# A change to a kernel

A Trainium2 kernel in raw Bass. Each change is traced through the code before it is run; then its result is given, and at the end why.

## The inputs

From the reference program:

~~~python
D_MODEL = 1024
BATCH = 1
SEQ = 512
DEPTH = 2
GRID_W = 64
CTX_LEN = 256
NORM_EPS = 1e-6
HEAD_DIM = D_MODEL // 16
GLA_HEADS = 4
GLA_DV = HEAD_DIM
GLA_DK = HEAD_DIM // 2
GLA_GATE_RANK = 16
GLA_TAU = 16.0
GLA_CHUNK = 64
NAT_HEADS = 4
NAT_DH = HEAD_DIM
NAT_WIN_R = 8
NAT_WIN_C = 16
DIFF_HEADS = 4
DIFF_DH = HEAD_DIM
Q_BLOCK = 128
ROPE_BASE = 10000.0
PEER_HEADS = 8
PEER_NKEYS = 128
PEER_EXPERTS = PEER_NKEYS * PEER_NKEYS
PEER_QDIM = 128
PEER_HALF = PEER_QDIM // 2
PEER_TOPK = 16
PEER_TOKEN_BLOCK = 128
GLA_WIDTH = GLA_HEADS * GLA_DV
NAT_WIDTH = NAT_HEADS * NAT_DH
DIFF_WIDTH = DIFF_HEADS * 2 * DIFF_DH
MIX_WIDTH = GLA_WIDTH + NAT_WIDTH + DIFF_WIDTH
PROJ_SIZES = (GLA_HEADS * GLA_DK, GLA_HEADS * GLA_DK, GLA_WIDTH, GLA_WIDTH, GLA_GATE_RANK, GLA_GATE_RANK,
              NAT_WIDTH, NAT_WIDTH, NAT_WIDTH, DIFF_WIDTH, DIFF_WIDTH, DIFF_WIDTH)
PROJ_WIDTH = sum(PROJ_SIZES)
kernel_name = "hybrid_gla_natten_diffattn_peer_dit"
def setup_inputs(seed: int = 0) -> dict:
    key = jax.random.key(seed)
    ks = jax.random.split(key, 21)
    D = D_MODEL
    def nrm(k, shape, s):
        return jax.random.normal(k, shape, jnp.float32) * s
    return {
        "x": nrm(ks[0], (BATCH, SEQ, D), 1.0),
        "c": nrm(ks[1], (BATCH, D), 1.0),
        "ctx": nrm(ks[2], (BATCH, CTX_LEN, D), 1.0),
        "c_ctx": nrm(ks[3], (D,), 1.0),
        "ada_w": nrm(ks[4], (DEPTH, D, 6 * D), 0.5 * D ** -0.5),
        "ada_b": nrm(ks[5], (DEPTH, 6 * D), 0.01),
        "norm1_g": 1.0 + nrm(ks[6], (DEPTH, D), 0.02),
        "norm2_g": 1.0 + nrm(ks[7], (DEPTH, D), 0.02),
        "w_in": nrm(ks[8], (DEPTH, D, PROJ_WIDTH), D ** -0.5),
        "gla_gate_up": nrm(ks[9], (DEPTH, 2, GLA_GATE_RANK, GLA_HEADS * GLA_DK), GLA_GATE_RANK ** -0.5),
        "gla_gate_b": 1.0 + nrm(ks[10], (DEPTH, 2, GLA_HEADS * GLA_DK), 0.1),
        "gla_norm_g": 1.0 + nrm(ks[11], (DEPTH, GLA_WIDTH), 0.02),
        "nat_rpb": nrm(ks[12], (DEPTH, NAT_HEADS, 2 * NAT_WIN_R - 1, 2 * NAT_WIN_C - 1), 0.1),
        "diff_lambda": nrm(ks[13], (DEPTH, 4, DIFF_DH), 0.1),
        "diff_norm_g": 1.0 + nrm(ks[14], (DEPTH, DIFF_WIDTH), 0.02),
        "w_out": nrm(ks[15], (DEPTH, MIX_WIDTH, D), MIX_WIDTH ** -0.5),
        "peer_wq": nrm(ks[16], (DEPTH, D, PEER_HEADS * PEER_QDIM), D ** -0.5),
        "peer_subkeys": nrm(ks[17], (DEPTH, 2, PEER_NKEYS, PEER_HALF), PEER_HALF ** -0.5),
        "peer_u": nrm(ks[18], (DEPTH, PEER_EXPERTS, D), D ** -0.5),
        "peer_v": nrm(ks[19], (DEPTH, PEER_EXPERTS, D), PEER_HEADS ** -0.5),
        "final_g": 1.0 + nrm(ks[20], (D,), 0.02),
    }
def setup_inputs(seed=0):
    import zlib
    import numpy as np
    out = dict(_drawn_inputs(seed))
    spreads = {}
    factors = {'ada_b': 3.184,
     'norm1_g': 5.821,
     'norm2_g': 15.387,
     'gla_gate_b': 5.074,
     'gla_norm_g': 8.0,
     'nat_rpb': 8.0,
     'diff_lambda': 5.866,
     'diff_norm_g': 37.867,
     'final_g': 8.747}
    for name, (base, spread) in spreads.items():
        noise = np.random.default_rng([zlib.crc32(name.encode()), seed]).standard_normal(out[name].shape)
        drawn = base * np.exp(spread * noise) if base else spread * noise
        out[name] = jnp.asarray(drawn.astype(out[name].dtype))
    for name, factor in factors.items():
        out[name] = (out[name] * factor).astype(out[name].dtype)
    return out
~~~

## The kernel

This version passes the check below. Parts that the changes do not touch are left out, as marked.

~~~python
from contextlib import ExitStack
from math import exp as _exp
import numpy as np
import concourse.bass as bass
from concourse import mybir
ALU = mybir.AluOpType
ACT = mybir.ActivationFunctionType
F32 = mybir.dt.float32
U8 = mybir.dt.uint8
U32 = mybir.dt.uint32
AX_X = mybir.AxisListType.X
P = 128
D = 1024
KD = D // P
DEPTH = 2
SEQ, CTX = 512, 256
CT, LT = CTX // P, SEQ // P
NT = CT + LT
TOK = NT * P
GRID_W = 64
EPS = 1e-6
GQ, GK, GV, GR, GG = 0, 128, 256, 512, 768
NQ, NK, NV = 800, 1056, 1312
DQ, DK, DV = 1568, 2080, 2592
PROJ = 3104
HEADS = 4
PROJ_CHUNKS = [(GQ, 512, True), (GR, 288, True), (NQ, 256, False), (NK, 512, True),
               (DQ, 512, False), (DK, 512, True), (DV, 512, True)]
LEVELS = [64, 32, 16, 8, 4, 2, 1]
NLEV = len(LEVELS) + 1
TAU = 16.0
# ... lines 32 to 37 stand in the diff
    return 0.8 - 0.6 * _exp(-0.3 * l)
def shape_constants():
    t = np.arange(SEQ)
    inv = np.float32(10000.0) ** (-np.arange(16, dtype=np.float32) / np.float32(16))
    rope = np.zeros((SEQ, 2, 2, 2, 16), np.float32)
    for a, pos in enumerate((t // GRID_W, t % GRID_W)):
        ang = pos.astype(np.float32)[:, None] * inv[None, :].astype(np.float32)
        rope[:, 0, a, 0] = rope[:, 0, a, 1] = np.cos(ang)
        rope[:, 1, a, 0] = -np.sin(ang)
        rope[:, 1, a, 1] = np.sin(ang)
    j, i = np.arange(P)[:, None], np.arange(P)[None, :]
    levels = np.zeros((P, 2, NLEV, P), np.float32)
    for n, s in enumerate(LEVELS):
# ... lines 51 to 54 left out
    block = (np.arange(P)[:, None] // 32 == np.arange(256)[None, :] // 64).astype(np.float32)
    q, k = np.arange(P)[:, None] % GRID_W, np.arange(GRID_W)[None, :]
    start = np.clip(q - 8, 0, GRID_W - 16)
# ... lines 58 to 63 left out
class Stage:
    def __init__(self, nc, name):
        self.nc, self.name, self.sems, self.gathers, self.stack = nc, name, [], [], ExitStack()
    def sem(self, name):
        s = self.stack.enter_context(self.nc.semaphore(f"{self.name}_{name}"))
        self.sems.append(s)
        return s
    def sb(self, name, shape, dt=F32):
        return self.stack.enter_context(self.nc.sbuf_tensor(f"{self.name}_{name}", shape, dt))
    def ps(self, name, shape):
        return self.stack.enter_context(self.nc.psum_tensor(f"{self.name}_{name}", shape, F32))
# ... lines 75 to 80 left out
                def _(sp):
                    for s in self.sems:
                        sp.sem_clear(s)
                if self.gathers:
                    @block.gpsimd
                    def _(pool):
                        pool.dma_reset()
                        for s in self.gathers:
                            pool.sem_clear(s)
        self.stack.close()
def linker(eng, sem):
    count = [0]
    def link(ins):
        count[0] += 1
        ins.then_inc(sem, 1)
        eng.wait_ge(sem, count[0])
    return link
def load(eng, dst, src, sem):
    eng.dma_start(dst, src).then_inc(sem, 16)
def row_bcast(ap, n=P):
# ... lines 101 to 120 stand in the diff
                for k in range(2):
# ... lines 122 to 174 stand in the diff
    sc, sh, g, junk = rows_of[:, 0:2], rows_of[:, 2:4], rows_of[:, 4], rows_of[:, 5]
    stat = st.sb("stat", [P, 4, NT])
    own = H is None
    h = st.sb("h", [P, 2, D]) if own else H
    tr = st.ps("htr", [P, 2, 2, 512])
    rows, ssq, mean, root, inv = (st.sem(x) for x in ("mod_rows", "ssq", "mean", "root", "inv"))
    coef, hs, hb, trs, shifts = (st.sem(x) for x in ("coef", "hscaled", "h", "htr", "shifts"))
    ev0, ev1 = ht
    tiles = list(range(t0, NT))
    n = len(tiles)
    streams = [0, 1] if t0 < CT else [1]
    @block.sync
    def _(sp):
        sp.dma_start(g, row_bcast(gain)).then_inc(rows, 16)
        for s in streams:
            sp.dma_start(sc[:, s], row_bcast(mod_row(m, l, 1 - s, which + 1))).then_inc(rows, 16)
        for s in streams:
            sp.dma_start(sh[:, s], row_bcast(mod_row(m, l, 1 - s, which))).then_inc(shifts, 16)
    @block.scalar
    def _(act):
        for i, t in enumerate(tiles if squares else []):
            if i:
                act.wait_ge(ssq, i)
            nc.scalar.activation(junk, m.X[:, t], ACT.Square, accum_out=m.ssq[:, t:t + 1]).then_inc(ssq, 1)
        act.wait_ge(mean, 1)
        nc.scalar.activation(stat[:, 2, t0:NT], stat[:, 1, t0:NT], ACT.Sqrt).then_inc(root, 1)
        for i, t in enumerate(tiles):
            act.wait_ge(trs, i + 1)
            nc.scalar.activation(HT[:, 0:4, t * P:(t + 1) * P], tr[:, i % 2, 0].rearrange("p (k n) -> p k n", n=P),
                                 ACT.Copy).then_inc(ev0, 1)
    @block.vector
    def _(dve):
        def coefficients():
            dve.wait_ge(rows, 16 * (1 + len(streams)))
            for s in streams:
                nc.vector.scalar_tensor_tensor(out=sc[:, s], in0=sc[:, s], scalar=1.0, in1=g,
                                               op0=ALU.add, op1=ALU.mult).then_inc(coef, 1)
        if squares:
            coefficients()
            dve.wait_ge(ssq, n)
        nc.vector.tensor_scalar(stat[:, 1, t0:NT], m.ssq[:, t0:NT], 1.0 / D, EPS, ALU.mult, ALU.add).then_inc(mean, 1)
        dve.wait_ge(root, 1)
        nc.vector.reciprocal(stat[:, 3, t0:NT], stat[:, 2, t0:NT]).then_inc(inv, 1)
        if not squares:
# ... lines 219 to 221 left out
        def evacuate(i):
            t = tiles[i]
            dve.wait_ge(trs, i + 1)
            nc.vector.tensor_copy(HT[:, 4:8, t * P:(t + 1) * P],
                                  tr[:, i % 2, 1].rearrange("p (k n) -> p k n", n=P)).then_inc(ev1, 1)
        for i, t in enumerate(tiles):
            if own and i >= 2:
                dve.wait_ge(trs, i - 1)
            nc.vector.scalar_tensor_tensor(out=h[:, i % 2 if own else t], in0=m.X[:, t], scalar=stat[:, 3, t:t + 1],
                                           in1=sc[:, 0 if t < CT else 1], op0=ALU.mult, op1=ALU.mult).then_inc(hs, 1)
# ... lines 232 to 235 left out
    def _(pool):
        pool.wait_ge(shifts, 16 * len(streams))
        for i, t in enumerate(tiles):
            pool.wait_ge(hs, i + 1)
            b = i % 2 if own else t
            nc.gpsimd.tensor_tensor(h[:, b], h[:, b], sh[:, 0 if t < CT else 1], ALU.add).then_inc(hb, 1)
    @block.tensor
    def _(pe):
        for i, t in enumerate(tiles):
            pe.wait_ge(hb, i + 1)
            if i >= 2:
                pe.wait_ge(ev0, i - 1)
                pe.wait_ge(ev1, i - 1)
            for k in range(KD):
                mm = nc.tensor.transpose(tr[:, i % 2, k // 4, (k % 4) * P:(k % 4 + 1) * P],
                                         h[:, i % 2 if own else t, k * P:(k + 1) * P], m.ident)
            mm.then_inc(trs, 1)
            if after is not None:
# ... lines 254 to 266 stand in the diff
                c, t = work[i]
                wd = PROJ_CHUNKS[c][1]
                if i < NT:
                    pe.wait_ge(ht[0], t + 1)
                    pe.wait_ge(ht[1], t + 1)
                if i == 0 or work[i - 1][0] != c:
                    pe.wait_ge(ws[c % WR], 16 * (c // WR + 1))
                if i >= BANKS:
                    pe.wait_ge(ev, i - BANKS + 1)
                for k in range(KD):
                    mm = nc.tensor.matmul(acc[:, i % BANKS, 0:wd], HT[:, k, t * P:(t + 1) * P], w[:, c % WR, k, 0:wd],
# ... lines 278 to 286 stand in the diff
                    if c >= WR:
# ... lines 288 to 303 stand in the diff
        "peer_v", "final_g"]
def build(nc, a, out, stop=None, keep=None):
    m = Model()
    m.x, m.ctx = a["x"].rearrange("b t d -> (b t) d"), a["ctx"].rearrange("b t d -> (b t) d")
    m.c, m.c_ctx = a["c"].rearrange("b d -> (b d)"), a["c_ctx"]
    m.ada_w, m.ada_b, m.rpb, m.w_in = a["ada_w"], a["ada_b"], a["nat_rpb"], a["w_in"]
    m.c_small, m.c_rope, m.c_levels = a["small"], a["rope"], a["levels"]
    m.a = a
    m.mods = nc.dram_tensor("mods", (DEPTH, 2, 6 * D), F32, kind="Internal").ap()
    m.rpb_pad = nc.dram_tensor("rpb_pad", (DEPTH * HEADS * 15, GRID_W, P), F32, kind="Internal").ap()
    with ExitStack() as ctx:
        def sb(name, shape, dt=F32):
            return ctx.enter_context(nc.sbuf_tensor(name, shape, dt))
        m.X = sb("X", [P, NT, D])
        m.silu = sb("silu", [P, 2, KD])
# ... lines 319 to 324 stand in the diff
        m.iota = m.small[:, P + 256 + GRID_W:SMALL]
        m.ug = [ctx.enter_context(nc.semaphore(f"u_rows{i}")) for i in range(RING)]
        m.vg = [ctx.enter_context(nc.semaphore(f"v_rows{i}")) for i in range(RING)]
        setup(nc, m)
        for l in range(DEPTH):
            layer(nc, m, l, stop)
            if stop is not None:
                return
        finish(nc, m, out)
def layer(nc, m, l, stop):
    t0 = CT if l == DEPTH - 1 else 0
    with nc.sbuf_tensor(f"Y{l}", [P, NT, D], F32) as Y:
        with nc.sbuf_tensor(f"PR{l}", [P, NT, PROJ], F32) as PR:
            with nc.sbuf_tensor(f"HT{l}", [P, KD, TOK], F32) as HT:
                project(nc, m, l, HT, PR, Y)
# ... lines 340 to 354 left out
def bcast(ap, at, n):
    dims = [list(x) for x in ap.ap]
    return bass.AP(ap.tensor, ap.offset, dims[:at] + [[0, n]] + dims[at:])
def stretch(ap, n):
    dims = [list(x) for x in ap.ap]
    assert dims[-1][1] == 1
    return bass.AP(ap.tensor, ap.offset, dims[:-1] + [[0, n]])
def gla(nc, m, l, PR, Y):
    t0 = CT if l == DEPTH - 1 else 0
    n_out = NT - t0
    orders = [[0, 1, 2, 3, 4, 5], [1, 0, 5, 4, 3, 2]]
    with ExitStack() as ctx:
        def sb(name, shape):
            return ctx.enter_context(nc.sbuf_tensor(f"gla{l}_{name}", shape, F32))
        QT, KT = sb("QT", [P, TOK]), sb("KT", [P, TOK])
        B = sb("B", [P, 2, NT, P + 1])
        QW = sb("QW", [P, 2, TOK])
        S = sb("S", [P, 2, NT, 256])
        gla_gates(nc, m, l, PR, QT, KT, B, QW, S, orders)
        gla_scores(nc, m, l, t0, PR, Y, QT, KT, B, QW, S, orders)
def gla_gates(nc, m, l, PR, QT, KT, B, QW, S, orders):
    with Stage(nc, f"gates{l}") as st:
# ... lines 377 to 382 left out
        tr = st.ps("tr", [P, 2, 512])
        Z = st.ps("Z", [P, 2, 1024])
        acc = st.ps("acc", [P, 2, 512])
        small, btr, bready, trs, qk, evq, evk, evg, zs = (st.sem(x) for x in (
            "small", "btr", "bready", "trs", "qk", "evq", "evk", "evg", "zs"))
        lns, expd, expw, gs, minz, kw, ktr, kn, us, upd, chain, aux, args = (st.sem(x) for x in (
            "lns", "expd", "expw", "gs", "minz", "kw", "ktr", "kn", "us", "upd", "chain", "aux", "args"))
        zbs = st.sem("zbs")
        steps = [(d, n) for n in range(NT - 1) for d in range(2)]
        with nc.Block() as block:
            @block.sync
            def _(sp):
                sp.dma_start(up[:], m.a["gla_gate_up"][l].rearrange("d r c -> r d c")).then_inc(small, 16)
                sp.dma_start(brow[:], m.a["gla_gate_b"][l]).then_inc(small, 16)
            @block.tensor
            def _(pe):
                pe.wait_ge(small, 32)
                nc.tensor.transpose(acc[:, 0, 0:2], brow[:], m.small[0:2, 0:2]).then_inc(btr, 1)
                for t in range(NT):
# ... lines 402 to 407 left out
                    for d in range(2):
                        mm = nc.tensor.transpose(tr[0:16, t % 2, (2 + d) * P:(3 + d) * P],
                                                 PR[:, t, GG + 16 * d:GG + 16 * d + 16], m.ident)
                    mm.then_inc(trs, 1)
# ... lines 412 to 423 left out
                for i, (d, n) in enumerate(steps):
# ... lines 425 to 430 left out
                    nc.tensor.matmul(acc[:, i % 2, 0:256], KN[:, d, t], PR[:, t, GV:GV + 256],
                                     start=True, stop=True).then_inc(upd, 1)
            @block.scalar
            def _(act):
# ... lines 435 to 447 left out
                for d in range(2):
                    act.wait_ge(args, d + 1)
                    first, second = B[:, d, :, 1 - d:P + 1 - d], a[:, d].rearrange("p (t s) -> p t s", s=P)
                    e3, g3 = (x[:, d].rearrange("p (t s) -> p t s", s=P) for x in (e, g))
                    nc.scalar.activation(e3, first, ACT.Exp, scale=1.0 / TAU).then_inc(expw, 1)
                    nc.scalar.activation(g3, second, ACT.Exp, scale=1.0 / TAU).then_inc(expw, 1)
                    nc.scalar.activation(tot[:, d], B[:, d, :, P], ACT.Exp, scale=1.0 / TAU).then_inc(expd, 1)
                for i, (d, n) in enumerate(steps):
# ... lines 456 to 458 left out
            def _(dve):
# ... lines 460 to 464 left out
                nc.vector.tensor_copy(bcol[:], acc[:, 0, 0:2]).then_inc(bready, 1)
# ... lines 466 to 471 left out
                for d in range(2):
                    dve.wait_ge(zs, d + 1)
                    nc.vector.tensor_scalar(g[:, d], Z[:, d, 0:TOK], bcol[:, d:d + 1], None, ALU.add).then_inc(zbs, 1)
# ... lines 475 to 493 left out
                for i, (d, n) in enumerate(steps):
                    t = orders[d][n]
                    dve.wait_ge(upd, i + 1)
                    nc.vector.tensor_tensor(U[:, d], acc[:, i % 2, 0:256], m.block, ALU.mult).then_inc(us, 1)
# ... lines 498 to 500 left out
def gla_scores(nc, m, l, t0, PR, Y, QT, KT, B, QW, S, orders):
    tiles = [(d, t) for d in range(2) for t in range(t0, NT)]
    n_dir = NT - t0
    BANKS = 6
    POOL_HEADS = 2
    with Stage(nc, f"glascore{l}") as st:
# ... lines 507 to 510 left out
        A = st.sb("A", [P, 2, HEADS, P])
        sc = st.ps("sc", [P, BANKS, 512])
        O = st.ps("O", [P, 2, 512])
        qown, loaded = st.sem("qown"), st.sem("loaded")
        masked, zeroed, subs, absd, decays, khat, qhat, qdiag, scs, cps, outs, ev0, ev1 = (st.sem(x) for x in (
            "masks", "zeroed", "subs", "absd", "decays", "khat", "qhat", "qdiag", "scores", "copies", "outs", "ev0", "ev1"))
        head_rows = [slice(32 * h, 32 * h + 32) for h in range(HEADS)]
        with nc.Block() as block:
            @block.sync
            def _(sp):
                for d in range(2):
                    if d:
                        sp.wait_ge(masked, d)
                    sp.dma_start(levels[:], m.c_levels.rearrange("p (d n i) -> p d n i", d=2, n=NLEV)[:, d]).then_inc(loaded, 16)
# ... lines 525 to 557 left out
            def _(pool):
                nc.gpsimd.memset(Q[:], 0.0).then_inc(zeroed, 1)
                pool.wait_ge(zeroed, 1)
                for n, (d, t) in enumerate(tiles):
                    pool.wait_ge(decays, n + 1)
                    if n >= 2:
                        pool.wait_ge(scs, NLEV * (n - 1))
                    for h, rows in enumerate(head_rows[:POOL_HEADS]):
                        if n or h:
                            pool.wait_ge(qhat, POOL_HEADS * n + h)
                        nc.gpsimd.tensor_tensor(Q[rows, n % 2, 0:NLEV - 1, h], K[rows, n % 3],
                                                bcast(QT[rows, t * P:(t + 1) * P], 1, NLEV - 1), ALU.mult).then_inc(qhat, 1)
                    pool.wait_ge(qown, n + 1)
                    pool.wait_ge(qhat, POOL_HEADS * (n + 1))
                    nc.gpsimd.tensor_tensor(K[:, n % 3], K[:, n % 3], bcast(KT[:, t * P:(t + 1) * P], 1, NLEV - 1),
                                            ALU.mult).then_inc(khat, 1)
            @block.tensor
            def _(pe):
                def output(n):
# ... lines 577 to 582 left out
                    for h in range(HEADS):
                        mm = nc.tensor.matmul(O[:, n % 2, 64 * h:64 * h + 64], A[:, n % 2, h], PR[:, t, GV + 64 * h:GV + 64 * h + 64],
                                              start=False, stop=h == HEADS - 1, skip_group_check=True)
                    mm.then_inc(outs, 1)
                for n, (d, t) in enumerate(tiles):
                    pe.wait_ge(khat, n + 1)
                    pe.wait_ge(qdiag, n + 1)
                    for lv in range(NLEV):
                        k = n * NLEV + lv
                        if k >= BANKS:
                            pe.wait_ge(cps, k - BANKS + 1)
                        keys = K[:, n % 3, lv] if lv < NLEV - 1 else KT[:, t * P:(t + 1) * P]
                        nc.tensor.matmul(sc[:, k % BANKS], keys, Q[:, n % 2, lv].rearrange("p h i -> p (h i)"),
# ... lines 596 to 600 left out
            def _(dve):
# ... lines 602 to 610 left out
                def queries(n):
# ... lines 612 to 615 left out
                    for h in range(POOL_HEADS, HEADS):
                        rows = head_rows[h]
                        ins = nc.vector.tensor_tensor(Q[rows, n % 2, 0:NLEV - 1, h], K[rows, n % 3],
                                                      bcast(QT[rows, t * P:(t + 1) * P], 1, NLEV - 1), ALU.mult)
                    ins.then_inc(qown, 1)
                def evacuate(n):
                    d, t = tiles[n]
                    if d == 1:
# ... lines 624 to 626 left out
                        nc.vector.tensor_tensor(Y[:, t, 0:256], Y[:, t, 0:256], O[:, n % 2, 0:256], ALU.add).then_inc(ev1, 1)
# ... lines 628 to 632 left out
                for n, (d, t) in enumerate(tiles):
                    if n >= 2:
                        dve.wait_ge(outs, n - 1)
                    for lv in range(NLEV):
                        k = n * NLEV + lv
                        dve.wait_ge(scs, k + 1)
                        src = sc[:, k % BANKS].rearrange("p (h i) -> p h i", h=HEADS)
                        mask = bcast(masks[:, d, lv], 1, HEADS)
# ... lines 641 to 656 left out
def attention(nc, m, l, PR, Y, kind):
    diff = kind == "diff"
    maps = 2 if diff else 1
    last = l == DEPTH - 1
# ... lines 661 to 664 left out
    tq = CT if last else 0
    units = [(t, h) for t in range(tq, NT) for h in range(HEADS)]
    keys = [TOK if t >= CT else CTX for t, _ in units]
# ... lines 668 to 670 left out
    with Stage(nc, f"{kind}{l}") as st:
        QT, KT = st.sb("QT", [P, CQ, 2, TOK]), st.sb("KT", [P, CQ, TOK])
        E = st.sb("E", [P, 2, maps, TOK])
        AT = st.sb("AT", [P, 2, TOK])
        stat = st.sb("stat", [P, 3, 16])
        S = st.ps("S", [P, 2, 1024])
        tr = st.ps("tr", [P, 2, 512])
        O = st.ps("O", [P, 2, 512])
        names = ("prep", "evq", "evk", "scores", "negs", "exps", "sums", "chain", "probs", "trs", "eva", "evb", "outs",
                 "oev")
        prep, evq, evk, scores, negs, exps, sums, chain, probs, trs, eva, evb, outs, oev = (st.sem(x) for x in names)
        loads, zeroed = st.sem("loads"), st.sem("zeroed")
        if diff:
# ... lines 684 to 687 left out
            lams, lexp = st.sem("lams"), st.sem("lexp")
        else:
            bias = st.sb("bias", [P, HEADS, 16, GRID_W])
# ... lines 691 to 693 left out
            G_STEPS, SILU_AT, ROOT_AT = range(2, 9), 1, 6
            n_out = NT - tq
            g_gain, g_silu, g_sq = st.sb("ggain", [P, 256]), st.sb("gsilu", [P, NT, 256]), st.sb("gsq", [P, NT, 256])
            g_stat = st.sb("gstat", [P, 4, NT * HEADS])
            g_gains, g_silus, g_chain, g_mean, g_root = (st.sem(x) for x in ("ggains", "gsilus", "gchain", "gmean", "groot"))
            rotary, biases, biased, pchain = st.sem("rotary"), st.sem("biases"), st.sem("biased"), st.sem("pchain")
        with nc.Block() as block:
            @block.sync
            def _(sp):
                if diff:
                    sp.dma_start(lam[:].rearrange("p a b -> p (a b)"), row_bcast(
                        m.a["diff_lambda"][l:l + 1].rearrange("l a b -> l (a b)")[0])).then_inc(loads, 16)
# ... lines 706 to 711 stand in the diff
                        src = bass.AP(row.tensor, (l * HEADS + h) * 15 * GRID_W * P + GRID_W - 1, [[P - 1, GRID_W], [GRID_W * P, 15], [1, GRID_W]])
                        sp.dma_start(bias[GRID_W * half:GRID_W * half + GRID_W, h, half:half + 15], src).then_inc(biases, 16)
            @block.gpsimd
            def _(pool):
                if diff:
                    return
                link = linker(pool, pchain)
                pool.wait_ge(biases, 128)
                b = bias[:, :, 1:15]
                for h in range(HEADS):
                    nc.gpsimd.tensor_tensor(b[:, h], b[:, h], bcast(m.window, 1, 14), ALU.add).then_inc(biased, 1)
                pool.wait_ge(rotary, 16)
                for t in range(CT, NT):
                    cos = bcast(rope[:, t - CT, 0:64], 1, 8)
                    sin = rope[:, t - CT, 64:128].rearrange("p (a h f) -> p a h f", a=2, h=2)
                    for c0 in (DQ, DK):
# ... lines 728 to 730 left out
                        for half in range(2):
                            src = x.rearrange("p (g a h f) -> p g a h f", g=8, a=2, h=2)[:, :, :, 1 - half]
                            dst = r2[:].rearrange("p (g a h f) -> p g a h f", g=8, a=2, h=2)[:, :, :, half]
                            ins = nc.gpsimd.tensor_tensor(dst, src, bcast(sin[:, :, half], 1, 8), ALU.mult)
                        link(ins)
                        link(nc.gpsimd.tensor_tensor(x, r1[:], r2[:], ALU.add))
            @block.tensor
            def _(pe):
                for t in range(NT):
# ... lines 740 to 742 left out
                    for c in range(CQ):
                        mm = nc.tensor.transpose(S[:, t % 2, 512 + c * P:512 + (c + 1) * P], PR[:, t, k0 + c * P:k0 + (c + 1) * P], m.ident)
                    for c in range(CQ if t >= tq else 0):
                        mm = nc.tensor.transpose(S[:, t % 2, c * P:(c + 1) * P], PR[:, t, q0 + c * P:q0 + (c + 1) * P], m.ident)
                    mm.then_inc(prep, 1)
# ... lines 748 to 750 left out
                def score(u):
                    t, h = units[u]
                    for j in range(maps):
# ... lines 754 to 758 left out
                        for a, b in ((0, 512), (512, TOK)) if wide[u] else ((0, CTX),):
                            mm = nc.tensor.matmul(S[:, g % 2, a:b], q, KT[:, c, a:b], start=True, stop=True)
                        mm.then_inc(scores, 1)
                def output(u):
# ... lines 763 to 769 left out
                    for c in range(nk):
                        mm = nc.tensor.matmul(O[:, u % 2, 0:dv], AT[:, u % 2, c * P:(c + 1) * P],
                                              PR[:, c, v0 + h * dv:v0 + (h + 1) * dv], start=c == 0, stop=c == nk - 1)
                    mm.then_inc(outs, 1)
                score(0)
                for u, (t, h) in enumerate(units):
# ... lines 776 to 782 left out
                    for c in range(keys[u] // P):
                        mm = nc.tensor.transpose(tr[:, c // 4, (c % 4) * P:(c % 4 + 1) * P], E[:, u % 2, 0, c * P:(c + 1) * P], m.ident)
                    mm.then_inc(trs, 1)
# ... lines 786 to 789 left out
            def _(act):
                for t in range(NT):
# ... lines 792 to 795 left out
                    for half in range(2):
                        rows = slice(64 * half, 64 * half + 64)
                        ins = nc.scalar.activation(QT[rows, :, half, t * P:(t + 1) * P],
                                                   S[rows, t % 2, 0:CQ * P].rearrange("p (c n) -> p c n", n=P),
# ... lines 800 to 804 left out
                def exponentials(u):
# ... lines 806 to 809 left out
                    for j in range(maps):
# ... lines 811 to 813 left out
                        if diff or not wide[u]:
                            nc.scalar.activation(E[:, s, j, 0:nk], S[:, g % 2, 0:nk], ACT.Exp, bias=neg,
                                                 accum_out=stat[:, r, 4 + j:5 + j]).then_inc(exps, 1)
                        else:
                            nc.scalar.activation(E[:, s, 0, 0:CTX], S[:, g % 2, 0:CTX], ACT.Exp, bias=neg,
                                                 accum_out=stat[:, r, 4:5])
                            nc.scalar.activation(E[:, s, 0, CTX:TOK], SB[:, s], ACT.Exp, bias=neg,
                                                 accum_out=stat[:, r, 5:6]).then_inc(exps, 1)
                def final(u):
# ... lines 823 to 828 left out
                    nc.scalar.activation(sq[:, 0:dv], O[:, u % 2, 0:dv], ACT.Square, scale=factor,
                                         accum_out=rstat[:, 0, u:u + 1]).then_inc(oev, 1)
                exponentials(0)
                for u in range(N):
# ... lines 833 to 843 left out
                    if not diff and u == ROOT_AT:
                        act.wait_ge(g_mean, 1)
                        nc.scalar.activation(g_stat[:, 2, 0:n_out * HEADS], g_stat[:, 1, 0:n_out * HEADS], ACT.Sqrt).then_inc(g_root, 1)
# ... lines 847 to 850 left out
            def _(dve):
# ... lines 852 to 858 left out
                if diff:
# ... lines 860 to 862 left out
                    nc.vector.tensor_tensor_reduce(out=sq[:, 64:128], in0=lam[:, 2], in1=lam[:, 3], scale=1.0, scalar=0.0,
                                                   op0=ALU.mult, op1=ALU.add, accum_out=lamv[:, 1:2]).then_inc(lams, 1)
# ... lines 865 to 867 left out
                def maxima(u):
                    t, h = units[u]
                    s, r, nk = u % 2, u % 3, keys[u]
                    for j in range(maps):
# ... lines 872 to 877 left out
                        if u == first_wide:
                            dve.wait_ge(biased, HEADS)
                        first = 7 - 2 * (t - CT)
# ... lines 881 to 884 left out
                def combine(u):
# ... lines 886 to 889 left out
                    if diff:
# ... lines 891 to 893 left out
                        nc.vector.scalar_tensor_tensor(out=E[:, s, 0, 0:nk], in0=E[:, s, 1, 0:nk], scalar=stat[:, r, 10:11],
                                                       in1=E[:, s, 0, 0:nk], op0=ALU.mult, op1=ALU.add).then_inc(probs, 1)
# ... lines 896 to 906 left out
                def gla_output(step):
# ... lines 908 to 913 left out
                    elif step == 2:
                        nc.vector.tensor_scalar(g_stat[:, 1, 0:n], g_stat[:, 0, 0:n], 1.0 / 64, EPS, ALU.mult, ALU.add).then_inc(g_mean, 1)
# ... lines 916 to 949 left out
def out_project(nc, m, l, t0, Y):
# ... lines 951 to 953 left out
    with Stage(nc, f"out{l}") as st:
        w = st.sb("w", [P, KD, D])
        gate = st.sb("gate", [P, 2, D])
        YT = st.sb("YT", [P, KD, TOK])
        part = st.sb("part", [P, 2, 512])
        tr = st.ps("tr", [P, 2, 2, 512])
        acc = st.ps("acc", [P, 4, 512])
        gain, junk = st.sb("gain", [P, 512]), st.sb("junk", [P, D])
        squared = st.sem("squared")
        gains, means, roots, chain, normed = (st.sem(x) for x in ("gains", "means", "roots", "chain", "normed"))
        ws, gates, trs, ev0, ev1, prods, scaled, added = (st.sem(x) for x in (
            "w", "gates", "trs", "ev0", "ev1", "prods", "scaled", "added"))
        with nc.Block() as block:
            @block.sync
            def _(sp):
                sp.dma_start(gain[:], row_bcast(m.a["diff_norm_g"][l])).then_inc(gains, 16)
                sp.dma_start(w[:], m.a["w_out"][l].rearrange("(k p) n -> p k n", p=P)).then_inc(ws, 16)
                for s in range(2):
                    sp.dma_start(gate[:, s], row_bcast(mod_row(m, l, 1 - s, 2))).then_inc(gates, 16)
            @block.tensor
            def _(pe):
                for i, t in enumerate(tiles):
# ... lines 976 to 978 left out
                    for k in range(KD):
                        if k == KD // 2:
                            pe.wait_ge(normed, i + 1)
                        mm = nc.tensor.transpose(tr[:, i % 2, k // 4, (k % 4) * P:(k % 4 + 1) * P],
# ... lines 983 to 985 left out
                for i, t in enumerate(tiles):
                    pe.wait_ge(ev0, i + 1)
                    pe.wait_ge(ev1, i + 1)
                    for half in range(2):
# ... lines 990 to 992 left out
                        for k in range(KD):
                            mm = nc.tensor.matmul(acc[:, j % 4], YT[:, k, t * P:(t + 1) * P], w[:, k, half * 512:(half + 1) * 512],
# ... lines 995 to 997 left out
            def _(act):
                act.wait_ge(means, 1)
                nc.scalar.activation(rstat[:, 2, 0:n], rstat[:, 1, 0:n], ACT.Sqrt).then_inc(roots, 1)
                for i, t in enumerate(tiles):
                    act.wait_ge(trs, i + 1)
                    nc.scalar.activation(YT[:, 0:4, t * P:(t + 1) * P], tr[:, i % 2, 0].rearrange("p (k n) -> p k n", n=P),
                                         ACT.Copy).then_inc(ev0, 1)
                for i, t in enumerate(tiles):
                    act.wait_ge(added, 2 * i + 2)
                    if i:
                        act.wait_ge(squared, i)
                    nc.scalar.activation(junk[:], m.X[:, t], ACT.Square, accum_out=m.ssq[:, t:t + 1]).then_inc(squared, 1)
# ... lines 1010 to 1041 left out
            def _(pool):
                for i, t in enumerate(tiles):
                    for half in range(2):
                        j = 2 * i + half
                        x = m.X[:, t, half * 512:(half + 1) * 512]
                        pool.wait_ge(scaled, j + 1)
                        nc.gpsimd.tensor_tensor(x, x, part[:, j % 2], ALU.add).then_inc(added, 1)
def finish(nc, m, out):
    with Stage(nc, "finish") as st:
        g, junk, stat, y = st.sb("g", [P, D]), st.sb("junk", [P, D]), st.sb("stat", [P, 4, LT]), st.sb("y", [P, LT, D])
        rows, ssq, mean, root, inv, ys, stored = (st.sem(x) for x in ("rows", "ssq", "mean", "root", "inv", "y", "stored"))
        with nc.Block() as block:
            @block.sync
            def _(sp):
                sp.dma_start(g[:], row_bcast(m.a["final_g"])).then_inc(rows, 16)
                for t in range(LT):
                    sp.wait_ge(ys, t + 1)
                    sp.dma_start(out[0, t * P:(t + 1) * P], y[:, t]).then_inc(stored, 16)
                sp.wait_ge(stored, 16 * LT)
            @block.scalar
            def _(act):
                for t in range(LT):
                    if t:
                        act.wait_ge(ssq, t)
                    nc.scalar.activation(junk[:], m.X[:, CT + t], ACT.Square, accum_out=stat[:, 0, t:t + 1]).then_inc(ssq, 1)
                act.wait_ge(mean, 1)
                nc.scalar.activation(stat[:, 2], stat[:, 1], ACT.Sqrt).then_inc(root, 1)
            @block.vector
            def _(dve):
                dve.wait_ge(ssq, LT)
                nc.vector.tensor_scalar(stat[:, 1], stat[:, 0], 1.0 / D, EPS, ALU.mult, ALU.add).then_inc(mean, 1)
                dve.wait_ge(root, 1)
                nc.vector.reciprocal(stat[:, 3], stat[:, 2]).then_inc(inv, 1)
                dve.wait_ge(inv, 1)
                dve.wait_ge(rows, 16)
                for t in range(LT):
                    nc.vector.scalar_tensor_tensor(out=y[:, t], in0=m.X[:, CT + t], scalar=stat[:, 3, t:t + 1], in1=g[:],
                                                   op0=ALU.mult, op1=ALU.mult).then_inc(ys, 1)
def peer(nc, m, l, t0):
    with ExitStack() as ctx:
        def sb(name, shape, dt=F32):
            return ctx.enter_context(nc.sbuf_tensor(f"peer{l}_{name}", shape, dt))
# ... lines 1084 to 1091 left out
        s.idxf, s.part, s.partf = sb("idxf", [P, 2, PH, TOPK]), sb("part", [P, 2, SLOTS], U32), sb("partf", [P, 2, SLOTS])
# ... lines 1093 to 1096 left out
        with nc.sbuf_tensor(f"H2T{l}", [P, KD, TOK], F32) as HT:
# ... lines 1098 to 1104 left out
            s.ada, s.rows = sb("ada", [P, KD, 256]), sb("adarows", [2, 512])
# ... lines 1106 to 1108 left out
    work = [(h, a, b) for a, b in spans for h in range(PH)]
# ... lines 1110 to 1113 left out
        rows = st.sb("rows", [NKEYS, 2, 64])
        scratch = st.sb("scratch", [P, 6, D])
        acc = st.ps("acc", [P, 2, 512])
        ps = st.ps("keys", [P, 2, 512])
        sems = search_sems(st)
        ws = [st.sem("w0"), st.sem("w1")]
        ht = st.sem("ht0"), st.sem("ht1")
# ... lines 1121 to 1124 left out
            def _(sp):
                sp.dma_start(rows[:], m.a["peer_subkeys"][l].rearrange("s n d -> n s d")).then_inc(keys, 16)
                for i in range(2):
                    sp.dma_start(w[:, :, 512 * i:512 * i + 512], m.a["peer_wq"][l].rearrange("(k p) n -> p k n", p=P)[
                        :, :, 512 * i:512 * i + 512]).then_inc(ws[i], 16)
# ... lines 1130 to 1150 left out
            def _(act):
                for i, (h, a, b) in enumerate(work):
                    act.wait_ge(prods, i + 1)
                    nc.scalar.activation(s.QT[:, h, a:b], acc[:, i % 2, 0:b - a], ACT.Copy).then_inc(sems.queries, 1)
                    if i == SOFT_AFTER:
                        softmax_exp(nc, act, s, sems, 0)
            @block.vector
            def _(dve):
                link = linker(dve, sems.chain)
                dve.wait_ge(trs, 1)
                nc.vector.tensor_copy(s.sub[:], ps[:, 0, 0:NKEYS]).then_inc(turned, 1)
                for h in range(PH):
                    search(nc, dve, link, s, sems, ps, h)
                select(nc, dve, link, s, sems, l, 0, 0)
# ... lines 1165 to 1231 left out
        st.sem(x) for x in ("queries", "keyed", "searched", "shifted", "soft", "chosen", "chain"))
    return sems
def peer_tiles(nc, m, l, t0, s):
# ... lines 1235 to 1240 left out
    CW = 256
# ... lines 1242 to 1247 left out
        acc = st.ps("acc", [P, 2, 2, 512])
        ps = st.ps("keys", [P, 2, 512])
        tr = st.ps("tr", [P, 512])
        mod = st.ps("mod", [P, 512])
        sems = search_sems(st)
        ug, vg = m.ug, m.vg
        st.gathers = ug + vg
# ... lines 1255 to 1257 left out
        adas, rows_in, modded, added, stored = (st.sem(x) for x in ("adas", "rowsin", "modded", "added", "stored"))
# ... lines 1259 to 1307 left out
            def _(act):
                act.wait_ge(zeroed, 1)
                for j in range(T + 1):
                    if j:
                        act.wait_ge(dots, SLOTS * j)
                        if j > 1:
                            act.wait_ge(weights, j - 1)
                        nc.scalar.activation(s.gelu[:], s.dots[:, (j - 1) % 2], ACT.Gelu_apprx_tanh).then_inc(gelus, 1)
                        act.wait_ge(wtr, j)
                        act.wait_ge(sums, GROUPS * (j - 1))
                        for g in range(GROUP):
                            place = bass.AP(s.spread[:].tensor, g * 32 * 32, [[P * 32, P], [33, 32]])
                            ins = nc.scalar.activation(place, tr[:, P + 32 * g:P + 32 * g + 32], ACT.Copy)
                        ins.then_inc(spread, 1)
                    if j + 1 < T:
                        softmax_exp(nc, act, s, sems, j)
# ... lines 1324 to 1420 left out
~~~

## The check

Each version is built for the chip and then run in the instruction-level simulator with its race detector on. The run must end, and the outputs must be finite and agree with the reference within bounds. A version can fail by a data race, a semaphore race, a deadlock, NaN or inf, wrong values, a read of memory that it has not written, or a refusal by the build. The simulator fills memory that was never written with NaN and refuses most reads of bytes that still belong to an earlier tile.

## Change 1, to the kernel above

~~~diff
--- before.py
+++ after.py
@@ -32,6 +32,7 @@
 PH, TOPK, NKEYS = 8, 16, 128
 SLOTS = PH * TOPK
 EXPERTS = NKEYS * NKEYS
+ADA_PART = 2048
 RING = 8
 NEG = -3.0e38
 def lam_init(l):
@@ -101,20 +102,33 @@
     return bass.AP(ap.tensor, ap.offset, [[0, n]] + [list(x) for x in ap.ap][-1:])
 class Model:
     pass
+def ada_strips(nc, m, acc, w, k):
+    for strip in range(4):
+        mm = nc.tensor.matmul(acc[32 * strip:32 * strip + 2], m.silu[:, :, k], w[:, 512 * strip:512 * strip + 512],
+                              start=k == 0, stop=k == KD - 1)
+    return mm
+def ada_bias(eng, m, rows, part, sem):
+    for strip in range(4):
+        b = m.ada_b[0:1, ADA_PART * part + 512 * strip:ADA_PART * part + 512 * strip + 512]
+        eng.dma_start(rows[32 * strip:32 * strip + 2], bass.AP(b.tensor, b.offset, [[0, 2], [1, 512]])).then_inc(sem, 16)
+def ada_store(eng, m, rows, part, sem):
+    for strip in range(4):
+        at = ADA_PART * part + 512 * strip
+        eng.dma_start(m.mods[0][:, at:at + 512], rows[32 * strip:32 * strip + 2]).then_inc(sem, 16)
 def setup(nc, m):
-    NC, RINGW = 12, 4
     with Stage(nc, "setup") as st:
-        w = st.sb("ada", [P, RINGW, KD, 512])
+        w = st.sb("ada", [P, KD, ADA_PART])
         cond = st.sb("cond", [2 * KD, P])
         silu_rows = st.sb("silurows", [2 * KD, P])
-        rows = st.sb("rows", [2, NC * 512])
-        pad = st.sb("pad", [DEPTH * HEADS * 15, P])
-        acc = st.ps("acc", [P, 4, 512])
+        rows = st.sb("rows", [P, 512])
+        junk = st.sb("junk", [P, D])
+        acc = st.ps("acc", [P, 512])
         tr = st.ps("tr", [P, 512])
-        consts, conds, biases, rpb = st.sem("consts"), st.sem("conds"), st.sem("biases"), st.sem("rpb")
-        ada = [st.sem(f"ada{i}") for i in range(RINGW)]
-        silu_ready, used, added = st.sem("silu"), st.sem("used"), st.sem("added")
-        stored, padded, silu_tr, silu_col, stream = (st.sem(x) for x in ("stored", "padded", "silutr", "silucol", "stream"))
+        consts, conds, biases = st.sem("consts"), st.sem("conds"), st.sem("biases")
+        ada = [st.sem(f"ada{i}") for i in range(KD)]
+        silu_ready, used, added, squared = st.sem("silu"), st.sem("used"), st.sem("added"), st.sem("squared")
+        stored, padded, silu_tr, silu_col = (st.sem(x) for x in ("stored", "padded", "silutr", "silucol"))
+        x_in, ctx_in = st.sem("xin"), st.sem("ctxin")
         with nc.Block() as block:
             @block.sync
             def _(sp):
@@ -122,53 +136,50 @@
                     sp.dma_start(cond[KD * k:KD * k + KD], (m.c if k == 0 else m.c_ctx).rearrange(
                         "(k p) -> k p", p=P)).then_inc(conds, 16)
                 sp.dma_start(m.small[:, :], m.c_small).then_inc(consts, 16)
-                for c in range(NC):
-                    if c >= RINGW:
-                        sp.wait_ge(used, c - RINGW + 1)
-                    sp.dma_start(w[:, c % RINGW], m.ada_w[0].rearrange("(k p) n -> p k n", p=P)[
-                        :, :, c * 512:(c + 1) * 512]).then_inc(ada[c % RINGW], 16)
-                sp.wait_ge(added, NC)
-                sp.dma_start(m.mods[0], rows[:]).then_inc(stored, 16)
-                sp.wait_ge(stored, 16)
+                for k in range(KD):
+                    sp.dma_start(w[:, k], m.ada_w[0, k * P:(k + 1) * P, 0:ADA_PART]).then_inc(ada[k], 16)
+                sp.wait_ge(added, 4)
+                ada_store(sp, m, rows, 0, stored)
+                sp.wait_ge(stored, 64)
             @block.scalar
             def _(act):
-                for k in range(2):
-                    act.dma_start(rows[k:k + 1], m.ada_b[0:1]).then_inc(biases, 16)
+                ada_bias(act, m, rows, 0, biases)
+                act.dma_start(m.X[:, 0:CT, :], m.ctx.rearrange("(t p) d -> p t d", p=P)).then_inc(ctx_in, 16)
+                act.dma_start(m.X[:, CT:NT, :], m.x.rearrange("(t p) d -> p t d", p=P)).then_inc(x_in, 16)
+                act.wait_ge(padded, 1)
+                act.dma_start(m.pad[:, 48:79], m.rpb.rearrange("l h r c -> (l h r) c")).then_inc(m.rpb_in, 16)
                 act.wait_ge(conds, 32)
                 nc.scalar.activation(silu_rows[:], cond[:], ACT.Silu).then_inc(silu_ready, 1)
-                act.wait_ge(padded, 1)
-                act.dma_start(pad[:, 48:79], m.rpb.rearrange("l h r c -> (l h r) c")).then_inc(rpb, 16)
-                act.wait_ge(rpb, 16)
-                act.dma_start(m.rpb_pad, bcast(pad[:], 1, GRID_W)).then_inc(rpb, 16)
-                act.wait_ge(used, NC // 2)
-                act.dma_start(m.X[:, 0:CT, :], m.ctx.rearrange("(t p) d -> p t d", p=P)).then_inc(stream, 16)
-                act.dma_start(m.X[:, CT:NT, :], m.x.rearrange("(t p) d -> p t d", p=P)).then_inc(stream, 16)
-                act.wait_ge(rpb, 32)
-                act.wait_ge(stream, 32)
+                act.wait_ge(m.rpb_in, 16)
+                act.dma_start(m.rpb_pad, bcast(m.pad[:], 1, GRID_W)).then_inc(m.rpb_in, 16)
+                for t in range(NT):
+                    if t == 0:
+                        act.wait_ge(ctx_in, 16)
+                    if t == CT:
+                        act.wait_ge(x_in, 16)
+                    if t:
+                        act.wait_ge(squared, t)
+                    nc.scalar.activation(junk[:], m.X[:, t], ACT.Square, accum_out=m.ssq[:, t:t + 1]).then_inc(squared, 1)
+                act.wait_ge(squared, NT)
             @block.tensor
             def _(pe):
                 pe.wait_ge(silu_ready, 1)
                 pe.wait_ge(consts, 16)
                 nc.tensor.transpose(tr[:, 0:2 * KD], silu_rows[:], m.small[0:2 * KD, 0:2 * KD]).then_inc(silu_tr, 1)
                 pe.wait_ge(silu_col, 1)
-                for c in range(NC):
-                    pe.wait_ge(ada[c % RINGW], 16 * (c // RINGW + 1))
-                    if c >= 4:
-                        pe.wait_ge(added, c - 3)
-                    for k in range(KD):
-                        mm = nc.tensor.matmul(acc[0:2, c % 4], m.silu[:, :, k], w[:, c % RINGW, k],
-                                              start=k == 0, stop=k == KD - 1)
-                    mm.then_inc(used, 1)
+                for k in range(KD):
+                    pe.wait_ge(ada[k], 16)
+                    ada_strips(nc, m, acc, w[:, k], k).then_inc(used, 1)
             @block.vector
             def _(dve):
-                nc.vector.memset(pad[:], 0.0).then_inc(padded, 1)
+                nc.vector.memset(m.pad[:], 0.0).then_inc(padded, 1)
                 dve.wait_ge(silu_tr, 1)
                 nc.vector.tensor_copy(m.silu[:].rearrange("p s k -> p (s k)"), tr[:, 0:2 * KD]).then_inc(silu_col, 1)
-                dve.wait_ge(biases, 32)
-                for c in range(NC):
-                    dve.wait_ge(used, c + 1)
-                    row = rows[:, c * 512:(c + 1) * 512]
-                    nc.vector.tensor_tensor(row, row, acc[0:2, c % 4], ALU.add).then_inc(added, 1)
+                dve.wait_ge(biases, 64)
+                dve.wait_ge(used, KD)
+                for strip in range(4):
+                    row = rows[32 * strip:32 * strip + 2]
+                    nc.vector.tensor_tensor(row, row, acc[32 * strip:32 * strip + 2], ALU.add).then_inc(added, 1)
 def mod_row(m, l, ctx, which):
     return m.mods[l].rearrange("s (w d) -> s w d", w=6)[ctx, which]
 def norm_modulate(nc, m, l, gain, which, t0, HT, st, block, ht, rows_of, H=None, after=None, squares=True):
@@ -254,13 +265,21 @@
                 after(pe, i)
 def project(nc, m, l, HT, PR, scratch):
     last = l == DEPTH - 1
-    WR, BANKS = 2, 4
+    first = l == 0
+    WR, BANKS, AR = 2, 3, 2
+    EARLY = min(NT - 1, BANKS)
+    ADA_FROM, ADA_STEP, PARTS = NT + 2, 2, (1, 2)
     with Stage(nc, f"proj{l}") as st:
         w = st.sb("w", [P, WR, KD, 512])
         acc = st.ps("acc", [P, BANKS, 512])
         ws = [st.sem(f"w{i}") for i in range(WR)]
         prods, ev = st.sem("prods"), st.sem("ev")
         ht = st.sem("ht0"), st.sem("ht1")
+        if first:
+            ada, rows = st.sb("ada", [P, AR, ADA_PART]), st.sb("rows", [P, len(PARTS), 512])
+            mod = st.ps("mod", [P, 512])
+            adas = [st.sem(f"ada{i}") for i in range(AR)]
+            biases, used, added, stored = (st.sem(x) for x in ("biases", "used", "added", "stored"))
         work = [(c, t) for c, (_, _, need) in enumerate(PROJ_CHUNKS) for t in range(NT) if need or not last or t >= CT]
         with nc.Block() as block:
             def product(pe, i):
@@ -278,9 +297,9 @@
                                           start=k == 0, stop=k == KD - 1)
                 mm.then_inc(prods, 1)
             def early(pe, i):
-                if i:
+                if 0 < i <= EARLY:
                     product(pe, i - 1)
-            norm_modulate(nc, m, l, m.a["norm1_g"][l], 0, 0, HT, st, block, ht, scratch, after=early)
+            norm_modulate(nc, m, l, m.a["norm1_g"][l], 0, 0, HT, st, block, ht, scratch, after=early, squares=not first)
             @block.sync
             def _(sp):
                 for c, (c0, wd, _) in enumerate(PROJ_CHUNKS):
@@ -288,16 +307,49 @@
                         sp.wait_ge(prods, sum(x[0] <= c - WR for x in work))
                     sp.dma_start(w[:, c % WR, :, 0:wd], m.w_in[l].rearrange("(k p) n -> p k n", p=P)[
                         :, :, c0:c0 + wd]).then_inc(ws[c % WR], 16)
+            ADA_N = len(PARTS) * KD if first else 0
+            def ada_step(i):
+                return (i - ADA_FROM) // ADA_STEP if i >= ADA_FROM and (i - ADA_FROM) % ADA_STEP == 0 else ADA_N
             @block.tensor
             def _(pe):
-                for i in range(NT - 1, len(work)):
+                for i in range(EARLY, len(work)):
                     product(pe, i)
+                    n = ada_step(i)
+                    if n < ADA_N:
+                        pe.wait_ge(adas[n % AR], 16 * (n // AR + 1))
+                        if n and n % KD == 0:
+                            pe.wait_ge(added, 4 * (n // KD))
+                        ada_strips(nc, m, mod, ada[:, n % AR], n % KD).then_inc(used, 1)
+            @block.scalar
+            def _(act):
+                if not first:
+                    return
+                for p, part in enumerate(PARTS):
+                    ada_bias(act, m, rows[:, p], part, biases)
+                for n in range(ADA_N):
+                    if n >= AR:
+                        act.wait_ge(used, n - AR + 1)
+                    k, at = n % KD, ADA_PART * PARTS[n // KD]
+                    act.dma_start(ada[:, n % AR], m.ada_w[0, k * P:(k + 1) * P, at:at + ADA_PART]).then_inc(adas[n % AR], 16)
+                for p, part in enumerate(PARTS):
+                    act.wait_ge(added, 4 * (p + 1))
+                    ada_store(act, m, rows[:, p], part, stored)
+                act.wait_ge(stored, 64 * len(PARTS))
             @block.vector
             def _(dve):
                 for i, (c, t) in enumerate(work):
                     c0, wd, _ = PROJ_CHUNKS[c]
                     dve.wait_ge(prods, i + 1)
                     nc.vector.tensor_copy(PR[:, t, c0:c0 + wd], acc[:, i % BANKS, 0:wd]).then_inc(ev, 1)
+                    n = ada_step(i)
+                    if n < ADA_N and n % KD == KD - 1:
+                        p = n // KD
+                        if p == 0:
+                            dve.wait_ge(biases, 64 * len(PARTS))
+                        dve.wait_ge(used, n + 1)
+                        for strip in range(4):
+                            row = rows[32 * strip:32 * strip + 2, p]
+                            nc.vector.tensor_tensor(row, row, mod[32 * strip:32 * strip + 2], ALU.add).then_inc(added, 1)
 SMALL = P + 256 + GRID_W + 16
 _INS = ["x", "c", "ctx", "c_ctx", "ada_w", "ada_b", "norm1_g", "norm2_g", "w_in", "gla_gate_up", "gla_gate_b",
         "gla_norm_g", "nat_rpb", "diff_lambda", "diff_norm_g", "w_out", "peer_wq", "peer_subkeys", "peer_u",
@@ -319,6 +371,8 @@
         m.ssq = sb("ssq", [P, NT])
         m.rstat = sb("rstat", [P, 4, NT * HEADS])
         m.small = sb("small", [P, SMALL])
+        m.pad = sb("rpbpad", [DEPTH * HEADS * 15, P])
+        m.rpb_in = ctx.enter_context(nc.semaphore("rpb_in"))
         m.ident = m.small[:, 0:P]
         m.block = m.small[:, P:P + 256]
         m.window = m.small[:, P + 256:P + 256 + GRID_W]
@@ -706,6 +760,7 @@
                     return
                 sp.dma_start(g_gain[:], row_bcast(m.a["gla_norm_g"][l])).then_inc(g_gains, 16)
                 sp.dma_start(rope[:], m.c_rope.rearrange("(t p) c -> p t c", p=P)).then_inc(rotary, 16)
+                sp.wait_ge(m.rpb_in, 32)
                 row = m.rpb_pad[0:1]
                 for half in range(2):
                     for h in range(HEADS):
~~~

### Trace

1. Hunks in order.
   - Constants: adds `ADA_PART = 2048`.
   - `ada_strips`, `ada_bias`, `ada_store`: four 512-column strips at partitions 0, 32, 64, 96 of one bank.
   - `setup`: computes modulation columns 0-2047 only. `w` becomes [P, 8, 2048], `rows` [P, 512], `acc` one bank. Squares of X move here, `pad` moves to `m.pad`, and the store to `rpb_pad` ends on `m.rpb_in`.
   - `project`: BANKS 4 to 3, `EARLY`; for layer 0, new `ada`, `rows`, `mod`, `adas` and four more semaphores, and `squares=not first`.
   - `build`: `m.pad`, `m.rpb_in`. `attention`: SP waits for `m.rpb_in` at 32.

2. Is the strip matmul legal? The output is `acc[32 * strip:32 * strip + 2]`, 512 fp32, exactly one bank. The stationary operand is `m.silu[:, :, k]`, [128, 2]; the moving one is [128, 512]. The Trainium skill's TensorE page allows output start partitions 0/32/64/96 and takes the column tile from them, so this is legal.

3. Do four interleaved groups in one bank wipe one another's sums? Each strip has `start=k == 0` and strip 1 starts while strip 0 is open. The skill's PSUM page says `first_mm` clears the bank only over the quadrants written, and that groups in different quadrants are independent. Strips own quadrants 0, 1, 2, 3, so k=1..7 accumulate correctly. Different column tiles may write one bank together. `used` sits on the last strip, and matmuls complete in program order.

4. `setup`, modulation path. SP loads eight `w[:, k]`, each with its own `ada[k]`; PE waits 16 on each, and `used` reaches 8. DVE waits `biases` 64 (four DMAs of 16) and `used` 8, then adds four rows. Both operands start at the same partition, one SBUF and one PSUM. SP waits `added` 4, issues four stores, and waits `stored` 64. Each counter is awaited at its full total, so partial DMA counts cannot pass it.

5. `setup`, the ACT stream. Could `pad` be stored before it is filled? DVE memset gives `padded` 1; ACT waits for it, loads columns 48-78, waits `m.rpb_in` 16, then stores. The memset waits on nothing, so no cycle with silu forms.
   Squares: t=0 waits `ctx_in` 16, t=2 waits `x_in` 16, each t>0 waits `squared` t for the shared `junk`, and the end waits 6. `m.ssq` is complete before the block closes.

6. A removed wait is `act.wait_ge(rpb, 32)` at the end of `setup`, so the DRAM store may still be in flight when the stage frees its tensors. Its source is `m.pad`, allocated in `build` and never reused; its semaphore is not in `self.sems`, so the stage's clear misses it. The reader, the bias DMA in `attention`, is on SP behind `sp.wait_ge(m.rpb_in, 32)`. The second layer's wait is already met. That closes the moved read.

7. Layer 0 norm with `squares=False`: ACT's loop is empty, and DVE reads `m.ssq` at once, written in step 5 before the stage boundary. `coefficients()` for this branch is in the left-out lines 219-221; not judged. It needs scale and shift, columns 0-2047, which `setup` stored and awaited. Layer 1 keeps `squares=True`.

8. Product schedule. `EARLY = min(5, 3)` = 3. `after` at i=1, 2, 3 runs products 0, 1, 2, none needing `ev`; i=4, 5 do nothing. The main loop starts at 3, so nothing is skipped or doubled. Product 3 waits `ev` 1 before reusing bank 0; product 20 waits `ev` 18, the copy of product 17 from bank 2. The bank count matches.

9. Modulation steps. `ADA_FROM` = 8, `ADA_N` = 16, so n=0 at i=8, n=7 at i=22, n=8 at i=24, n=15 at i=38. Layer 0 has 7 × 6 = 42 items, so all sixteen run; i=40 gives n=16, which is rejected. In layer 1 `ADA_N` is 0 and `n < ADA_N` never holds.

10. Can the ring race? ACT's load n waits `used` n-1, so load 2 waits for matmul 0 to complete. PE's wait for n=2 is `adas[0]` ≥ 32; load 2 cannot be issued until PE has passed the wait for 16, so one slot never has two DMAs in flight. Load 15 waits `used` 14.

11. Can PE, DVE and ACT lock? At i=22 PE finishes the product and then strips n=7, making `used` 8. DVE copies item 22, waits `biases` 128 (eight DMAs) and `used` 8, and adds four rows: `added` 4. PE's product 23 needs only `ev` 21; n=8 at i=24 waits `added` 4 before writing `mod`, so the bank is not read and written together. At i=38 `used` 16 leads to `added` 8. ACT reaches its stores after load 15, waits `added` 4 then 8, and finally `stored` 128. ACT's norm evacuations precede these loads and need no `used`. No cycle appears.

12. Coverage: parts 1 and 2 are columns 2048-6143. The gate row, `which` 2, is first read in `out_project`, after `stored` 128 and the end of the stage.

13. PSUM in layer 0 `project`: `acc` 3, `mod` 1, `htr` 4, total 8 banks. It fits exactly.

14. SBUF there, per partition: X, Y, HT 3 × 24576 = 73728; PR 74496; `w` 32768; `ada` 16384; `rows` 4096; `h` 8192; `stat` 96; `small` 1856; `silu` 64; `ssq` 24; `rstat` 384; `m.pad` 512. The total is 212600 bytes. The SBUF page gives 224 - 16, about 208 KiB, or about 212,800 bytes, leaving about 200 bytes. Rounding `ssq` to 32 bytes adds 8. Any further reserve the builder keeps is not shown; a small one would still fit.

15. Weighing: no ordering fault or wrong count was found. The riskiest new access is the late read of `rpb_pad`, closed by `sp.wait_ge(m.rpb_in, 32)`, with the reuse of `mod` closed by `pe.wait_ge(added, 4 * (n // KD))`. The remaining doubt is a build refusal, from the margin of about 200 bytes or the strip at partition 96. The forecast is a pass.

Verdict before the run: it passes the check (chance of passing: 80 in 100).

### Result

The version passed the check. It also gave the right result on a Trainium2 chip.

## Why change 1 passed

A near version deadlocked:

~~~text
DeadlockException: Deadlock detected!
simulate(): machine quiescent with 39 timeline(s) still parked — deadlock:
  Core 0: PE waits for DVE, DVE waits for PE.
  Core 0: PE is stuck at I-363 (Matmult, kernel.py:295): proj0_ev (Sem141) is 0 and must be >= 
~~~

From that version to this one:

~~~diff
--- before.py
+++ after.py
@@ -268,4 +268,5 @@
     first = l == 0
     WR, BANKS, AR = 2, 3, 2
+    EARLY = min(NT - 1, BANKS)
     ADA_FROM, ADA_STEP, PARTS = NT + 2, 2, (1, 2)
     with Stage(nc, f"proj{l}") as st:
@@ -297,5 +298,5 @@
                 mm.then_inc(prods, 1)
             def early(pe, i):
-                if i:
+                if 0 < i <= EARLY:
                     product(pe, i - 1)
             norm_modulate(nc, m, l, m.a["norm1_g"][l], 0, 0, HT, st, block, ht, scratch, after=early, squares=not first)
@@ -312,5 +313,5 @@
             @block.tensor
             def _(pe):
-                for i in range(NT - 1, len(work)):
+                for i in range(EARLY, len(work)):
                     product(pe, i)
                     n = ada_step(i)
~~~

The tight place is the loop in which PE mixes layer 0's products into the norm. DVE runs the norm's whole program before it reaches `nc.vector.tensor_copy(PR[...], acc[...]).then_inc(ev, 1)`, and the norm's `evacuate` waits `dve.wait_ge(trs, i + 1)`, up to 6 for the last tile. So no product issued before the last transposes may need `ev`.

The bank wait is `if i >= BANKS: pe.wait_ge(ev, i - BANKS + 1)`. The change cuts `BANKS` from 4 to 3, so product 3 needs `ev` 1. The near version's `if i:` issues product 3 at tile 4, with `trs` at 5 and tile 5 not yet transposed. PE waits for a copy; DVE waits for tile 5. The message agrees: "PE waits for DVE, DVE waits for PE", with `proj0_ev` at 0. The message names no product, but with `proj0_ev` at 0 the stuck Matmult belongs to product 3, the first in PE's order that waits for `ev`.

`if 0 < i <= EARLY` stops after products 0, 1 and 2, and `range(EARLY, len(work))` resumes at 3, after all transposes. With four banks the old `if i:` was safe: its first product needing `ev` was 4, issued at the last tile, after tile 5's transposes. The order of the two streams is read from the code, and each engine runs its own stream in order.

The trace in hindsight. The forecast was right. Step 8 decided it: "products 0, 1, 2, none needing `ev`" and product 3 waiting `ev` 1 from the main loop. It did not say why an early `ev` wait would hang, namely that DVE's copies stand behind the norm's evacuation of tile 5; step 11's deadlock search covered only the modulation steps. Step 14's 212600 bytes and its margin of about 200 bytes hold. The pass settles its doubts about the build: the SBUF margin and the strip at partition 96 were accepted, and the chip run gave the right result. Step 7 left `coefficients()` in the unseen lines, as it said.

To carry over. When a change lowers the number of PSUM banks in a loop that another phase already calls early, find the first early item that waits for an evacuation, and check that the evacuating engine can reach it without work the waiting engine has yet to issue.
